# A change to a kernel

A Trainium2 kernel in Tile. Each change is traced through the code before it is run; then its result is given, and at the end why.

## The inputs

From the reference program:

~~~python
D_MODEL = 2048
BATCH = 1
SEQ = 256
DEPTH = 1
HEAD_DIM = 64
N_MIXERS = 4
GROUP_WIDTH = D_MODEL // N_MIXERS
N_HEADS = GROUP_WIDTH // HEAD_DIM
NSA_KV_HEADS = 2
NSA_GQA = N_HEADS // NSA_KV_HEADS
CMP_LEN = 32
CMP_STRIDE = 16
SLC_LEN = 64
SLC_TOP = 16
WINDOW = 512
FORCE_BONUS = 1.0e3
N_BUCKETS = 32
MAX_DISTANCE = 1024
CONV_W = 3
CHUNK = 128
Q_BLOCK = 128
D_FF = -(-8 * D_MODEL // (3 * 256)) * 256
NEG_INF = -1.0e30
A_Q_COLS = N_HEADS * HEAD_DIM
A_KV_COLS = 6 * NSA_KV_HEADS * HEAD_DIM
A_GATE_COLS = 3 * N_HEADS
B_COLS = 3 * GROUP_WIDTH
C_COLS = 2 * GROUP_WIDTH
D_COLS = 3 * GROUP_WIDTH
SPLIT_POINTS = (A_Q_COLS, A_Q_COLS + A_KV_COLS, A_Q_COLS + A_KV_COLS + A_GATE_COLS, A_Q_COLS + A_KV_COLS + A_GATE_COLS + B_COLS, A_Q_COLS + A_KV_COLS + A_GATE_COLS + B_COLS + C_COLS)
W_IN_COLS = SPLIT_POINTS[-1] + D_COLS
DEPTH_2 = 2
GRID_W = 64
N_MIXERS_2 = 2
BLOCK_Q = 128
ROPE_THETA = 10000.0
RMS_EPS = 1e-6
LN_EPS = 1e-5
A_HEADS = 16
A_KV_HEADS = 4
def setup_inputs(seed=0):
    out = dict(first_inputs(seed))
    for name, value in second_inputs(seed + 1).items():
        if name != "x":
            out[name + "_2"] = value
    return out
def setup_inputs(seed=0):
    import zlib
    import numpy as np
    out = dict(_drawn_inputs(seed))
    spreads = {}
    factors = {'q_gain': 4.786, 'k_gain': 4.59, 'attn_q_gain_2': 23.227, 'attn_k_gain_2': 25.2}
    for name, (base, spread) in spreads.items():
        noise = np.random.default_rng([zlib.crc32(name.encode()), seed]).standard_normal(out[name].shape)
        drawn = base * np.exp(spread * noise) if base else spread * noise
        out[name] = __import__('jax').numpy.asarray(drawn.astype(out[name].dtype))
    for name, factor in factors.items():
        out[name] = (out[name] * factor).astype(out[name].dtype)
    return out
~~~

## The kernel

This version passes the check below. Parts that the changes do not touch are left out, as marked.

~~~python
import math
from contextlib import ExitStack
import numpy as np
import concourse.bass as bass
import concourse.tile as tile
from concourse import mybir
F32 = mybir.dt.float32
F32R = mybir.dt.float32r
I32 = mybir.dt.int32
AF = mybir.ActivationFunctionType
OP = mybir.AluOpType
AX = mybir.AxisListType
PSUM = bass.MemoryType.PSUM
DRAM = bass.MemoryType.DRAM
P = 128
T = 256
D = 2048
KT = D // P
FF = 5632
HFF = FF // P // 2
NCMP = 15
NEG = -1.0e30
ALPHA = 4.0 ** 0.25
SA = 3
WFB = 4
LAG = 1
GT = [f"B{k}" for k in range(6, 16)] + [f"A{k}" for k in range(6)]
NT = [f"A{k}" for k in range(6, 16)] + [f"B{k}" for k in range(6)]
HEAD = [i + 4 * g for i in range(4) for g in range(2)]
ar = np.arange
def plan():
    allk = [ar(P) + P * k for k in range(KT)]
    J = []
    def job(stage, kind, rows, tiles, kc, tag):
        J.append(dict(stage=stage, kind=kind, rows=rows, tiles=tiles, kc=kc, tag=tag))
    w = "w_in"
    kv = lambda i, g: 512 + i * 128 + g * 64 + ar(64)
    cat = np.concatenate
    job("a", "T", allk, [(w, cat([kv(0, g), kv(1, g)])) for g in range(2)], 4, "kcvc")
    job("a", "N", allk, [(w, cat([HEAD[c] * 64 + ar(64) for c in range(8)]))], 2, "aq")
    kwg = cat([kv(2, 0), kv(2, 1), kv(4, 0), kv(4, 1)]
              + [1280 + ar(8) * 3 + j for j in range(3)])
    job("a", "N", allk, [(w, kwg)], 3, "ak")
    job("a", "N", allk, [(w, cat([kv(3, 0), kv(3, 1), kv(5, 0), kv(5, 1)]))], 4, "av")
    B0, C0, D0 = 1304, 2840, 3864
    def dqk(i):
        job("a", "T", allk, [(w, D0 + 128 * i + ar(P)), (w, D0 + 512 + 128 * i + ar(P))], 4, ("dqk", i))
    for i in range(4):
        dqk(i)
        J[-1]["raw"] = i == 1
    job("a", "N", allk, [(w, D0 + 1024 + ar(512))], 2, "dv")
    job("a", "N", allk, [(w, C0 + 512 + ar(512))], 2, "cv")
    job("a", "N", allk, [(w, C0 + ar(512))], 2, "cu")
    for i in range(4):
        job("a", "T", allk, [(w, B0 + 512 + 128 * i + ar(P)), (w, B0 + 1024 + 128 * i + ar(P))], 4, ("bch", i))
        if i % 2:
            job("a", "T", allk, [(w, B0 + 128 * j + ar(P)) for j in (i - 1, i)], 4, ("bb", i - 1))
    perm = mix_perm()
    mixk = [perm[P * k:P * k + P] for k in range(KT)]
    for m in range(4):
        job("b", "T", mixk, [("w_out", P * (4 * m + j) + ar(P)) for j in range(4)], 2, ("wo", m))
    def pair(ff):
        return [("w_ffn_gate", P * ff + ar(P)), ("w_ffn_up", P * ff + ar(P))]
    for h in range(2):
        f0 = h * HFF
        js = list(range(f0, f0 + HFF))
        if h == 0:
            job("c", "T", allk, pair(js[0]) + pair(js[1]), 2, ("gu", js[0], 2))
            js = js[2:]
        for f in js:
            job("c", "T", allk, pair(f), 4, ("gu", f, 1))
        rows = [P * (f0 + f) + ar(P) for f in range(HFF)]
        for m in range(4):
            job("c", "T", rows, [("w_ffn_down", P * (4 * m + j) + ar(P)) for j in range(4)], 2, ("dn", h, m))
    w = "attn_w_in_2"
    job("d", "N", allk, [(w, 2048 + ar(512)), (w, 2560 + ar(512))], 1, "kv")
    gt = lambda a: [(w, 3072 + P * j + ar(P)) for j in (a, a + 1)]
    qn = lambda j: job("d", "N", allk, [(w, 512 * j + ar(512))], 2, ("q", j))
    for q, gs in ((0, (0,)), (1, (2,)), (2, (4,)), (3, (6, 8, 10, 12, 14))):
        qn(q)
        for g in gs:
            job("d", "T", allk, gt(g), 4, ("g", g))
    for m in range(4):
        job("d", "T", allk, [("attn_w_out_2", P * (4 * m + j) + ar(P)) for j in range(4)], 2, ("ao", m))
    w = "ret_w_in_2"
    a64 = ar(64)
    def rt(base):
        return [(w, cat([base + a64, base + 128 + a64])), (w, cat([base + 64 + a64, base + 192 + a64]))]
    def rg(h):
        for j in (0, 2):
            job("e", "T", allk, [(w, 8192 + 512 * h + P * (j + z) + ar(P)) for z in range(2)], 4, ("rg", h, j))
    for h in range(8):
        if h == 0:
            job("e", "T", allk, rt(256 * h) + rt(2048 + 256 * h), 2, ("rqk", h, 0))
        else:
            job("e", "T", allk, rt(256 * h), 4, ("rqk", h, 0))
            job("e", "T", allk, rt(2048 + 256 * h), 4, ("rqk", h, 2))
        job("e", "N", allk, [(w, 4096 + 512 * h + ar(512))], 2, ("rv", h))
        if 1 <= h <= 6:
            rg(h - 1)
    rg(6)
    rg(7)
    rows = [P * k + ar(P) for k in range(32)]
    for m in range(4):
        job("e", "T", rows, [("ret_w_out_2", P * (4 * m + j) + ar(P)) for j in range(4)], 2, ("ro", m))
    return J
def mix_perm():
    a = np.concatenate([HEAD[c] * 64 + ar(64) for c in range(8)])
    return np.concatenate([a, 1536 + ar(512), 1024 + ar(512), 512 + ar(512)])
def units(jobs):
    off, out = {}, []
    for j in jobs:
        st = j["stage"]
        nc_ = sum(len(t[1]) for t in j["tiles"])
        K = len(j["rows"])
        sizes = [(min(j["kc"], K - c) * nc_, False) for c in range(0, K, j["kc"])]
        if j.get("raw"):
            sizes = [z for n in sizes for z in (n, (1024, True))]
        j["u0"] = len(out)
        for n, raw in sizes:
            assert n <= 1024
# ... lines 122 to 125 left out
def shape_consts():
# ... lines 127 to 153 left out
    def inv_freq(half):
        e = -(ar(0, half, 2).astype(np.float32)) / np.float32(half)
        return np.power(np.float32(10000.0), e).astype(np.float32)
# ... lines 157 to 160 left out
    sgn = np.tile(np.repeat([-1.0, 1.0], 32), 2).astype(one)
    lay = lambda a: a.reshape(2, P, 128).transpose(1, 0, 2).reshape(P, 256)
    c["acos"] = lay(np.cos(ang))
    c["asin"] = lay(np.sin(ang) * sgn)
# ... lines 165 to 172 left out
def pack_inputs(inp):
# ... lines 174 to 176 left out
    W = {"w_in": f["w_in"][0], "w_out": f["w_out"][0], "w_ffn_gate": f["w_ffn_gate"][0],
# ... lines 178 to 181 left out
    for j in jobs:
# ... lines 183 to 185 left out
        for name, cc in j["tiles"]:
# ... lines 187 to 197 left out
        K = len(j["rows"])
# ... lines 199 to 238 left out
    def __init__(self, period):
        self.tasks = []
        self.acc = 0.0
        self.period = period
    def add(self, gen):
        t = [gen, 1, True, None]
        self.tasks.append(t)
        return t
# ... lines 247 to 259 left out
    def adv(self, ns):
        self.acc += ns
        while self.acc >= self.period:
            self.acc -= self.period
            for t in list(self.tasks):
                t[1] -= 1
                if t[1] <= 0 and t[2] and not (t[3] is not None and t[3][2]):
                    self.step(t)
    def drain(self, *ts):
        for t in ts:
            while t[2]:
                self.step(t)
    def drain_all(self):
        while self.tasks:
            for q in list(self.tasks):
                if q[2]:
                    self.step(q)
class XS:
    def __init__(self, S, n=16):
        self.S, self.t, self.by = S, [None] * n, {}
    def __getitem__(self, k):
        while self.t[k] is None:
            self.S.step(self.by[k])
        return self.t[k]
def body(tc, a, out, stop=None, dbg=None):
    nc = tc.nc
    PE, ACT, V, G = nc.tensor, nc.scalar, nc.vector, nc.gpsimd
    jobs = plan()
    us, _ = units(jobs)
    jq = list(jobs)
    S = Sched(650.0)
    top = ExitStack()
    pc = top.enter_context(tc.tile_pool(name="pc", bufs=1))
    pw = top.enter_context(tc.tile_pool(name="pw", bufs=4))
    pxs = top.enter_context(tc.tile_pool(name="pxs", bufs=1))
    pst = top.enter_context(tc.tile_pool(name="pst", bufs=4, space=PSUM))
    psm = top.enter_context(tc.tile_pool(name="psm", bufs=4))
    top.enter_context(tc.manual_schedule())
    wf, wh, wl = {}, {}, {}
    pos = dict(ld=0, sp=0, lo=0, u=0)
    def load(to):
        while pos["ld"] < min(len(us), to):
            q = pos["ld"]
            st, o, n, raw = us[q]
            wf[q] = pw.tile([P, 1024], F32, name="wf", tag="wf", bufs=WFB)
            nc.sync.dma_start(wf[q][:, :n], a["w_" + st][o:o + P * n].rearrange("(p n) -> p n", p=P))
            pos["ld"] += 1
    def prefetch(to):
        to = min(len(us), to)
        while pos["sp"] < to:
            load(pos["sp"] + WFB)
            q = pos["sp"]
            st, o, n, raw = us[q]
            if not raw:
                wh[q] = pw.tile([P, 1024], F32R, name="wh", tag="wh", bufs=4)
                ACT.activation(wh[q][:, :n], wf[q][:, :n], AF.Copy)
            pos["sp"] += 1
        low(to - LAG)
    def low(to):
        while pos["lo"] < to:
            q = pos["lo"]
            st, o, n, raw = us[q]
            if not raw:
                wl[q] = pw.tile([P, 1024], F32R, name="wl", tag="wl", bufs=4)
                V.tensor_tensor(wl[q][:, :n], wf[q][:, :n], wh[q][:, :n].bitcast(F32), OP.subtract)
                del wf[q]
            pos["lo"] += 1
    def next_unit(hold=False):
        u = pos["u"]
        if not hold:
            prefetch(u + SA + 1 + any(us[q][3] for q in range(u, min(u + SA, len(us)))))
        low(u + 1)
        load(u + WFB + SA + 1)
        pos["u"] += 1
        if us[u][3]:
            return wf.pop(u), None
        return wh.pop(u), wl.pop(u)
    banks = dict(n=0, pools=[(pst, "st")] * 4)
    def st():
        p, tag = banks["pools"][banks["n"] % len(banks["pools"])]
        banks["n"] += 1
        return p.tile([P, 512], F32, name="st", tag=tag)
    def more_banks(pool, n):
        banks["pools"] = [(pst, "st")] * 4 + [(pool, f"sx{i}") for i in range(n)]
        banks["n"] = 0
    def job_T(j, xs, evac, tail=1, raw=None, one=False, ext=False):
        K, nt, kc = len(j["rows"]), len(j["tiles"]), j["kc"]
        ps = [st() for _ in range(nt)]
        nch = -(-K // kc)
        for c in range(nch - tail + 1):
            w, ks = {}, []
            for cc in range(c, nch if c == nch - tail else c + 1):
                k0 = cc * kc
                kn = min(kc, K - k0)
                h, l = next_unit(tail > 1 and cc == nch - 1)
                hv = h[:, :kn * nt * P].rearrange("p (k m) -> p k m", k=kn)
                lv = l[:, :kn * nt * P].rearrange("p (k m) -> p k m", k=kn)
                for k in range(kn):
                    ks.append(k0 + k)
                    w[k0 + k] = hv[:, k], lv[:, k]
            if c == nch - tail:
                order = [(m, k) for m in range(nt) for k in ks]
            else:
                order = [(m, k) for k in ks for m in range(nt)]
            rw = next_unit()[0] if raw else None
            for n, (m, kk) in enumerate(order):
                x = xs[kk]
                hv, lv = w[kk]
                if raw:
                    raw(rw, c, n)
                cs = slice(m * P, m * P + P)
                if ext:
                    PE.matmul(ps[m][:, :T + 4], hv[:, cs], x[:, :T + 4], start=kk == 0, stop=False)
                    PE.matmul(ps[m][:, :T], hv[:, cs], x[:, T + 4:], start=False, stop=False)
                    PE.matmul(ps[m][:, :T + 2], lv[:, cs], x[:, :T + 2], start=False, stop=kk == K - 1)
                    if kk == K - 1:
                        evac(m, ps[m])
                    S.adv(340)
                    continue
                if one:
                    PE.matmul(ps[m][:, :T], hv[:, cs], x[:, :T], start=kk == 0, stop=False)
                    PE.matmul(ps[m][:, :T], hv[:, cs], x[:, T:], start=False, stop=False)
                else:
                    PE.matmul(ps[m], hv[:, cs], x, start=kk == 0, stop=False)
                PE.matmul(ps[m][:, :T], lv[:, cs], x[:, :T], start=False, stop=kk == K - 1)
                if kk == K - 1:
                    evac(m, ps[m])
                S.adv(325)
    def job_N(j, xs, evac):
        K, kc = len(j["rows"]), j["kc"]
        ns = [len(t[1]) for t in j["tiles"]]
        tot = sum(ns)
        ps = [[st() for _ in range(2)] for _ in ns]
        for k0 in range(0, K, kc):
            kn = min(kc, K - k0)
            h, l = next_unit()
            for k in range(kn):
                kk = k0 + k
                x = xs[kk]
                o = k * tot
                for m, n in enumerate(ns):
                    for tt in range(2):
                        xh = x[:, tt * P:tt * P + P]
                        xl = x[:, T + tt * P:T + tt * P + P]
                        p = ps[m][tt][:, :n]
                        PE.matmul(p, xh, h[:, o:o + n], start=kk == 0, stop=False)
                        PE.matmul(p, xh, l[:, o:o + n], start=False, stop=False)
                        PE.matmul(p, xl, h[:, o:o + n], start=False, stop=kk == K - 1)
                        if kk == K - 1:
                            evac(m, tt, ps[m][tt])
                        S.adv(650 * n / 512)
                    o += n
    def take():
        return jq.pop(0)
    def small(w=1, dt=F32):
        return psm.tile([P, w], dt, name="sm", tag=f"sm{w}", bufs=10 if w <= 2 else 4)
    def rsqrt(dst, src, mul, add, w, np_=P):
        t = small(w)[:np_]
        if mul is None:
            v = src
        else:
            v = small(w)[:np_]
            V.tensor_scalar(v, src, mul, add, OP.mult, OP.add)
        V.tensor_scalar(dst.bitcast(I32), v.bitcast(I32), -0.5, float(0x5F3759DF), OP.mult, OP.add)
        for _ in range(3):
            V.tensor_tensor(t, dst, v, OP.mult)
            V.scalar_tensor_tensor(t, t, -0.5, dst, OP.mult, OP.mult)
            V.scalar_tensor_tensor(dst, t, 1.5, dst, OP.add, OP.mult)
    def newx(n, k):
        return xtile(f"{n}{k}", F32R)
    def xtile(t, dt):
        if t in GT:
            return pxs.tile([P, 516], dt, name="x" + t[0], tag="x" + t)[:, :512]
        return pxs.tile([P, 512], dt, name="x" + t[0], tag="x" + t)
    def newg(k):
        return pxs.tile([P, 516], F32R, name="xg", tag="x" + GT[k])
    def split(x, src, g=None):
        if g is None:
            ACT.activation(x[:, :T], src, AF.Copy)
            yield 1
            V.tensor_tensor(x[:, T:], src, x[:, :T].bitcast(F32), OP.subtract)
        else:
            ACT.activation(x[:, :T], src, AF.Copy, scale=g)
            yield 1
            V.scalar_tensor_tensor(x[:, T:], src, g, x[:, :T].bitcast(F32), OP.mult, OP.subtract)
    def put(xs, n, k, src, g=None):
        def gen():
            x = newx(n, k)
            yield from split(x, src, g)
            xs.t[k] = x
        xs.by[k] = S.add(gen())
    def run(gen):
        for _ in gen:
            pass
    def col_sums(pp, tag, tiles):
        pcs = pp.tile([P, 512], F32, name="pcs", tag=tag)
        z = 0
        for t in tiles:
            for tt in range(2):
                PE.matmul(pcs[:, z:z + 1], t[:, tt * P:tt * P + P], ones[:, 0:1], start=True, stop=True)
                z += 1
        return pcs
    def rms_rows(pp, tag, ss, n, rc, dg, dst):
        ps = col_sums(pp, tag, [ss])
        yield 1
        rsqrt(rc, ps[:, :2], 1.0 / n, 1e-6, 2)
        for z in range(2):
            V.tensor_scalar(dg[:, z * P:z * P + P], ident, rc[:, z:z + 1], None, OP.mult)
        yield 5
        pb = pp.tile([P, 512], F32, name="pb", tag=tag)
        PE.matmul(pb[:, :T], ones, dg, start=True, stop=True)
        ACT.activation(dst, pb[:, :T], AF.Copy)
    NVEC = 7 * 16 + 2 + 12 + 8 + 16
    vec = pc.tile([P, NVEC], F32, name="vec")
    ident = pc.tile([P, P], F32, name="ident")
    ones = pc.tile([P, P], F32, name="ones")
    lgd = pc.tile([P, 16], F32, name="lgd")
    V.memset(ones, 1.0)
    deps = pc.tile([P, 1], F32, name="deps")
# ... lines 479 to 484 left out
    dexp = vec[:, 134:150]
    xA, xB = XS(S), XS(S)
    p12, p1 = ExitStack(), ExitStack()
    q1 = p12.enter_context(tc.tile_pool(name="q1", bufs=1))
    pm = p1.enter_context(tc.tile_pool(name="pm", bufs=1, space=PSUM))
    pd = p1.enter_context(tc.tile_pool(name="pd", bufs=1, space=DRAM))
    s2 = lambda name, shape=(P, 512), dt=F32: q1.tile(list(shape), dt, name=name, tag="s2", bufs=30)
    s1 = lambda name, shape=(P, T): q1.tile(list(shape), F32, name=name, tag="s1", bufs=12)
    mA = lambda: pm.tile([P, 512], F32, name="mA", tag="mA", bufs=2)
    mB = lambda: pm.tile([P, 512], F32, name="mB", tag="mB", bufs=1)
    def load_x(order):
        r = []
        for z in range(8):
            t = s2("xr", (P, 2, T))
            nc.sync.dma_start(t, a["xT"][z])
            r += [t[:, 0], t[:, 1]]
            order(z)
        return r
    ACT.dma_start(vec, a["vecs"])
    load(1)
    xr = load_x(lambda z: load((z + 1) // 2 + 1))
    G.dma_start(ident, a["ident"])
    NC1 = 128 * 3 + 8 + 2 + 30
    c1 = q1.tile([P, NC1], F32, name="c1")
    G.dma_start(c1, a["c1"])
    v1 = q1.tile([P, 96], F32, name="v1")
# ... lines 511 to 514 left out
    nones = q1.tile([P, P], F32, name="nones")
    V.memset(nones, -1.0)
    R1 = q1.tile([P, T], F32, name="R1")
    R1c = q1.tile([P, 2], F32, name="R1c")
    prefetch(1)
    for k in range(16):
        x = newx("A", k)
        run(split(x, xr[k], g1[:, k:k + 1]))
        xA.t[k] = x
        if k % 4 == 3 and k < 12:
            prefetch(k // 4 + 2)
# ... lines 526 to 541 left out
    def bias_task():
# ... lines 543 to 552 left out
        d0 = pd.tile([8, 512], F32, name="d0")
        G.dma_start(d0, rb[:8, :])
        yield 7
        dr = pd.tile([P, 8 * 512], F32, name="dr")
        s0 = d0[:]
        G.dma_start(dr, bass.AP(tensor=s0.tensor, offset=s0.offset, ap=[[0, P], [1, 8 * 512]]))
# ... lines 559 to 567 left out
    def ev_sum(p, mk=s1):
        t = mk("evt")
        ACT.activation(t, p[:, T:], AF.Copy)
        s = mk("evs")
        V.tensor_tensor(s, p[:, :T], t, OP.add)
        return s
    def ev_nat(L, n, nm, mk):
        def f(m, tt, p):
            S.drain(tN1)
            L[tt] = mk(nm)
            ACT.activation(L[tt][:, :n], p[:, :n], AF.Copy, scale=R1c[:, tt:tt + 1])
        return f
    zT = s2("zT", (P, 2, T))
    zb = q1.tile([P, 2, NCMP, 32], F32, name="zb")
    zs = {}
    def ev_kcvc(m, p):
        zs[m] = ev_sum(p)
        if m:
            S.add(zb_task())
    def zb_task():
        yield tN1
        for g in range(2):
            G.tensor_tensor(zT[:, g, :], zs[g], R1, OP.mult)
        for g in range(2):
            base = zT[:, g, :]
            ov = bass.AP(tensor=base.tensor, offset=base.offset, ap=[base.ap[0], [16, NCMP], [1, 32]])
            G.tensor_tensor(zb[:, g], ov, posc[:, None, :].to_broadcast([P, NCMP, 32]), OP.add)
# ... lines 595 to 599 left out
    def gelu2(x, w, mk, e=G):
        q = mk("gq")[:, :w]
        e.tensor_tensor(q, x, x, OP.mult)
        yield 1
        V.tensor_scalar(q, q, 0.044715, 1.0, OP.mult, OP.add)
        yield 1
        e.tensor_tensor(q, q, x, OP.mult)
        yield 5
        ACT.activation(q, q, AF.Tanh, scale=math.sqrt(2.0 / math.pi))
        yield 2
        V.scalar_tensor_tensor(q, q, 1.0, x, OP.add, OP.mult)
        return q
# ... lines 612 to 643 left out
    def task_A():
# ... lines 645 to 678 left out
        for tt in range(2):
# ... lines 680 to 713 left out
            po = pm.tile([P, 512], F32, name="mO", tag="mO", bufs=1)
# ... lines 715 to 717 left out
            W = P * nkt
# ... lines 719 to 770 left out
    gate = [pc.tile([P, 24], F32, name=f"gate{tt}") for tt in range(2)]
    gq8 = pc.tile([P, 1], F32, name="gq8")
# ... lines 773 to 807 left out
    def ev_dqk(i):
        def f(m, p):
            s = ev_sum(p)
            G.tensor_tensor(dqk[m][i // 2][:, i % 2, :], s, R1, OP.mult)
        return f
    job_T(take(), xA, ev_dqk(0))
    ph = mB()
    def cmp(w, c, n):
        PE.matmul(ph[:, :30], w[:, n * P:n * P + P], zb[:, :, :, 8 * c + n], start=c + n == 0, stop=c == 3 and n == 7)
    job_T(take(), xA, ev_dqk(1), raw=cmp)
# ... lines 818 to 842 left out
        def post(pt, lb, dview):
            V.tensor_tensor(lb, lb, pt, OP.add)
            yield 1
            ACT.activation(lb, lb, AF.Exp)
            yield 1
            d = dview(lb)
            G.tensor_tensor(d, d, mlt[:, None, :].to_broadcast([P, d.shape[1], P]), OP.mult)
# ... lines 850 to 852 left out
        pend = None
# ... lines 854 to 899 left out
    def sg_task():
        yield 10
        for z in range(2):
            G.tensor_tensor(sg[z], sg[z], tril[:, None, :].to_broadcast([P, 4, P]), OP.mult)
# ... lines 904 to 928 left out
    bacc = q1.tile([P, T], F32, name="bacc")
    R1q = q1.tile([P, T], F32, name="R1q")
# ... lines 931 to 933 left out
    def by_task(i, c, h):
        zp = q1.tile([P, T + 2], F32, name="zp", tag="zp", bufs=1)
# ... lines 936 to 947 left out
    def ev_bch(i):
        def f(m, p):
            bch[m] = ev_sum(p)
            if m == 1:
                tBy[i] = S.add(by_task(i, bch[0], bch[1]))
        return f
    def ev_bb(i0):
        def f(m, p):
            i = i0 + m
            s = ev_sum(p)
            S.drain(tBy[i])
            last = i == 3
            r = braw[i // 2][:, i % 2, :]
            e = V if last else G
            e.tensor_tensor(r, s, zy[i], OP.mult)
            if nb[0] == 0:
                e.tensor_tensor(bacc, r, r, OP.mult)
            else:
                q = s1("bq")
                e.tensor_tensor(q, r, r, OP.mult)
                e.tensor_tensor(bacc, bacc, q, OP.add)
            nb[0] += 1
# ... lines 970 to 989 left out
        xB.by[k] = (tA, tD, tC)[k // 4]
    for k in range(12, 16):
        xB.by[k] = tB
    acc2 = q1.tile([P, T], F32, name="acc2")
    def sq_acc(k):
        if k == 0:
            G.tensor_tensor(acc2, xr[k], xr[k], OP.mult)
        else:
            q = s1("accq")
            ACT.activation(q, xr[k], AF.Square)
            G.tensor_tensor(acc2, acc2, q, OP.add)
    def ev_wo(mm):
        def f(m, p):
            k = 4 * mm + m
            V.tensor_tensor(xr[k], p[:, :T], xr[k], OP.add)
            V.tensor_tensor(xr[k], p[:, T:], xr[k], OP.add)
            def gen():
                yield 1
                x = newx("A", k)
                yield from split(x, xr[k], g2[:, k:k + 1])
                xA2.t[k] = x
                yield 3
                sq_acc(k)
            xA2.by[k] = S.add(gen())
        return f
    xA2 = XS(S)
    if dbg is not None and "mix" in dbg:
        for k in range(16):
            dump_t = q1.tile([P, 512], F32, name="dmp", tag="dmp", bufs=1)
# ... lines 1019 to 1027 left out
    xr = load_x(lambda z: None)
# ... lines 1029 to 1032 left out
    pm = p2.enter_context(tc.tile_pool(name="pm2", bufs=1, space=PSUM))
# ... lines 1034 to 1047 left out
    R2 = q1.tile([P, T], F32, name="R2")
    def norm2():
        for k in range(16):
            yield xA2.by[k]
        yield 2
        yield from rms_rows(pm, "m", acc2, D, small(2), t1("dg"), R2)
# ... lines 1054 to 1056 left out
        def f(m, p):
            S.drain(tN2)
            s = ev_sum(p, t1)
            j = f0 + m // 2 - h * HFF
            def gate():
                G.tensor_tensor(s, s, R2, OP.mult)
                yield 2
                ACT.activation(s, s, AF.Silu)
                yield 1
                G.tensor_tensor(s, s, R2, OP.mult)
            def up(tg, gs):
                yield 1
                yield tg
                V.tensor_tensor(s, s, gs, OP.mult)
                x = s2("act", (P, 512), F32R)
                yield 1
                yield from split(x, s)
                act.t[j] = x
            if m % 2 == 0:
                sg[0] = (S.add(gate()), s)
            else:
                act.by[j] = S.add(up(*sg[0]))
        return f
    def ev_dn(h, mm):
        def f(m, p):
            k = 4 * mm + m
            V.tensor_tensor(xr[k], p[:, :T], xr[k], OP.add)
            V.tensor_tensor(xr[k], p[:, T:], xr[k], OP.add)
            if h:
                put(x2, "B", k, xr[k])
        return f
# ... lines 1088 to 1138 left out
    class LN:
        tag = "m"
        NS = 4
        def __init__(self, pool, x, pair, done=None):
            self.base = pool
            t = lambda n: pool.tile([P, T], F32, name=n, tag=n)
            self.c, self.s, self.q = t("lnc"), t("lns"), t("lnq")
            self.x, self.pair, self.done = x, pair, done
            self.tpre = S.add(self.pre())
        def pools(self, pool, pp):
            self.pool, self.pp = pool, pp
        def pre(self):
            for k in range(16):
# ... lines 1152 to 1156 left out
                if k % 2:
                    t = self.base.tile([P, T], F32, name="lnt", tag="lnt", bufs=3)
# ... lines 1159 to 1163 left out
        def begin(self):
            self.task = S.add(self.shift())
        def shift(self):
            yield 5
            pb = self.pp.tile([P, 512], F32, name="lp", tag=self.tag)
# ... lines 1169 to 1179 left out
        def add(self, k):
            if k >= self.NS:
                S.add(self.stat(k))
            elif k == 0:
                G.tensor_copy(self.c, xr[k])
            else:
                G.tensor_tensor(self.c, self.c, xr[k], OP.add)
        def head(self):
            self.ps = self.pp.tile([P, 512], F32, name="pcs", tag=self.tag)
            for tt in range(2):
                PE.matmul(self.ps[:, 2 + tt:3 + tt], ones, deps, start=tt == 0, stop=False,
                          skip_group_check=True)
        def stat(self, k):
# ... lines 1193 to 1196 left out
            elif k < 14 or self.done:
                sq = self.base.tile([P, T], F32, name="lnt", tag="lnt", bufs=3)
# ... lines 1199 to 1209 left out
            else:
                sq = self.pool.tile([P, T], F32, name="lnu", tag=f"lnu{k}")
# ... lines 1212 to 1217 left out
        def sums(self, s, q, last):
            for z, t in ((0, s), (2, q)):
                for tt in range(2):
                    PE.matmul(self.ps[:, z + tt:z + tt + 1], t[:, tt * P:tt * P + P], ones[:, 0:1],
                              start=False, stop=last, skip_group_check=True)
        def finish(self):
# ... lines 1224 to 1231 left out
            dg = self.pool.tile([P, 512], F32, name="lndg", tag="lndg")
            rm = self.pool.tile([P, T], F32, name="lnrm", tag="lnrm")
            pb = self.pp.tile([P, 512], F32, name="lpb", tag=self.tag + "b")
# ... lines 1235 to 1247 left out
            pn = self.pp.tile([P, 512], F32, name="lpn", tag=self.tag)
            PE.matmul(pn[:, :T], ones, dg[:, T:], start=True, stop=True)
            self.rm = pb[:, :T], rm, pn[:, :T]
    def ev_res(ln, mm):
        def f(m, p):
            k = 4 * mm + m
            S.drain(ln.tpre)
            if k >= ln.NS:
                S.drain(ln.task)
            V.tensor_tensor(xr[k], p[:, :T], xr[k], OP.add)
            if mm < 3 or ln.done:
                V.tensor_tensor(xr[k], p[:, T:], xr[k], OP.add)
            ln.add(k)
        return f
    p3l, p3 = ExitStack(), ExitStack()
    pln = p3l.enter_context(tc.tile_pool(name="pln", bufs=1))
    q3 = p3.enter_context(tc.tile_pool(name="q3", bufs=1))
    pm = p3.enter_context(tc.tile_pool(name="pm3", bufs=1, space=PSUM))
    more_banks(pm, 0)
    w2 = lambda name, shape=(P, 512), dt=F32: q3.tile(list(shape), dt, name=name, tag="w2", bufs=13)
    w1 = lambda name: q3.tile([P, T], F32, name=name, tag="w1", bufs=6)
    mT = lambda: pm.tile([P, 512], F32, name="mT", tag="mT", bufs=1)
    mS = lambda: pm.tile([P, 512], F32, name="mS", tag="mS", bufs=1)
    mP = lambda: pm.tile([P, 512], F32, name="mP", tag="mP", bufs=1)
    mO = lambda: pm.tile([P, 512], F32, name="mO", tag="mO", bufs=1)
    cs = w2("cs", (P, 2, 2, P))
# ... lines 1274 to 1276 left out
    rope = q3.tile([P, 4, 2, P], F32, name="rope")
    for z in range(4):
        G.tensor_tensor(rope[:, z], cs[:, z % 2], gr[:, z:z + 1, :].to_broadcast([P, 2, P]), OP.mult)
    kTh = q3.tile([P, 4, T], F32R, name="kTh")
    kTl = q3.tile([P, 4, T], F32R, name="kTl")
    vh = q3.tile([P, 2, 512], F32R, name="vh")
    vl = q3.tile([P, 2, 512], F32R, name="vl")
    raw = {}
    def ev_kv(m, tt, p):
        if m == 0:
            raw[("k", tt)] = w2("kraw")
            ACT.activation(raw[("k", tt)], p, AF.Copy)
        else:
            ACT.activation(vh[:, tt], p, AF.Copy)
            V.tensor_tensor(vl[:, tt], p, vh[:, tt].bitcast(F32), OP.subtract)
    def ev_q(j):
        def f(m, tt, p):
            raw[(j, tt)] = w2("qraw")
            ACT.activation(raw[(j, tt)], p, AF.Copy)
        return f
# ... lines 1297 to 1333 left out
    def og_task(h, o):
        s = sl.pop(h)
        V.scalar_tensor_tensor(s, o, 0.5, s, OP.mult, OP.mult)
        x = newx("A", h)
        yield 10
        yield from split(x, s)
        og.t[h] = x
    osb = {}
    def heads():
        s1_, s2_ = {}, {}
        for n in range(18):
# ... lines 1345 to 1366 left out
            if n < 16:
# ... lines 1368 to 1371 left out
                for tt in range(2):
                    o = slice(tt * P, tt * P + P)
                    PE.matmul(pv[:, tt], qh[:, m, o], kTh[:, j], start=True, stop=False)
                    PE.matmul(pv[:, tt], qh[:, m, o], kTl[:, j], start=False, stop=False)
                    PE.matmul(pv[:, tt], ql[:, m, o], kTh[:, j], start=False, stop=True)
            if pt is not None:
                ph_, pl_ = w2("ph", (P, 2, T), F32R), w2("pl", (P, 2, T), F32R)
# ... lines 1379 to 1384 left out
            if pt is not None:
                V.tensor_tensor(pl_, pv1, ph_.bitcast(F32), OP.subtract)
                s2_[n - 1] = (ph_, pl_)
            yield 1
# ... lines 1389 to 1407 left out
    def ev_g(j0):
        def f(m, p):
            h = j0 + m
            t = w1("evt")
            ACT.activation(t, p[:, T:], AF.Copy)
            s = q3.tile([P, T], F32, name="sl", tag="sl", bufs=8)
            V.tensor_tensor(s, p[:, :T], t, OP.add)
            def gen():
                yield 2
                ACT.activation(t, s, AF.Tanh, scale=0.5)
                yield 8
                V.scalar_tensor_tensor(s, t, 1.0, s, OP.add, OP.mult)
                sl[h] = s
                if h in osb:
                    yield from og_task(h, osb.pop(h))
                else:
                    og.by[h] = tH
            og.by[h] = S.add(gen())
        return f
    job_N(take(), x2, ev_kv)
    tK = S.add(qk_task("k", 1, kTh, kTl, None, True))
    tH = None
    while jq[0]["tag"][0] in ("q", "g"):
        j = take()
        if j["tag"][0] == "q":
            z = j["tag"][1]
            job_N(j, x2, ev_q(z))
            S.drain(tK)
            qT3[z] = (q3.tile([P, 4, T], F32R, name="qh", tag="qh", bufs=2),
                      q3.tile([P, 4, T], F32R, name="ql", tag="ql", bufs=2),
                      q3.tile([P, 4, 2], F32, name="rs", tag="rs", bufs=2))
            tQ[z] = S.add(qk_task(z, 0, *qT3[z], False))
            if z == 0:
                tH = S.add(heads())
        else:
            job_T(j, x2, ev_g(j["tag"][1]))
    def pair0(k):
        if k in (0, 14):
            return pln.tile([P, 512], F32, name="xr", tag=f"xr{k}")
        return pxs.tile([P, 512], F32, name="xr", tag=f"xB{k // 2 - 1}")
    xg, x3 = XS(S), XS(S)
    def gain(k):
        if k >= 10:
            yield 4
        x = newg(k)
        g = lng[0][:, k:k + 1]
        ACT.activation(x[:, :T], xr[k], AF.Copy, scale=g)
        G.tensor_copy(x[:, T:T + 4], cgb[:, k])
        yield 2
        V.scalar_tensor_tensor(x[:, T + 4:], xr[k], g, x[:, :T].bitcast(F32), OP.mult, OP.subtract)
        xg.t[k] = x
    def gain_by(k):
        xg.by[k] = S.add(gain(k))
        if k == 15:
            tap.append(S.add(norm0()))
            tap.append(S.add(apply0()))
        yield 1
    ln0 = LN(pln, x2, pair0, gain_by)
    job_T(take(), og, ev_res(ln0, 0), 2)
    S.drain_all()
    p3.close()
    p3 = ExitStack()
    q3 = p3.enter_context(tc.tile_pool(name="q3b", bufs=1))
    pm = p3.enter_context(tc.tile_pool(name="pm3b", bufs=1, space=PSUM))
    more_banks(pm, 2)
    ln0.pools(q3, pm)
    cgb = q3.tile([P, 16, 4], F32R, name="cgb")
    for z, v in enumerate((lng[0], lnb[0])):
        ACT.activation(cgb[:, :, z], v, AF.Copy)
        V.tensor_tensor(cgb[:, :, 2 + z], v, cgb[:, :, z].bitcast(F32), OP.subtract)
    tap = []
    def norm0():
        yield 4
        ln0.head()
        ln0.sums(ln0.s, ln0.q, True)
        yield 1
        yield from ln0.finish()
    def apply0():
        yield tap[0]
        rm = ln0.rm
        for z in range(2):
            G.tensor_tensor(xr[z], xr[z], rm[1], OP.mult)
        pend = []
        for k in range(16):
            if k + 2 < 16:
                G.tensor_tensor(xr[k + 2], xr[k + 2], rm[1], OP.mult)
            V.tensor_tensor(xr[k], xr[k], rm[2], OP.add)
            x = xtile(NT[k], F32R)
            y = q3.tile([P, T], F32, name="lny", tag="lny", bufs=4)
            g, o = lng[0][:, k:k + 1], lnb[0][:, k:k + 1]
            ACT.activation(x[:, :T], xr[k], AF.Identity, scale=g, bias=o)
            if k % 3 == 1:
                V.tensor_scalar(y, xr[k], g, o, OP.mult, OP.add)
            else:
                ACT.activation(y, xr[k], AF.Identity, scale=g, bias=o)
            pend.append((k, x, y))
            while len(pend) > (0 if k == 15 else 1):
                kk, px, py = pend.pop(0)
                (G if kk % 3 == 1 else V).tensor_tensor(px[:, T:], py, px[:, :T].bitcast(F32), OP.subtract)
                x3.t[kk] = px
            yield 1 + (k % 3 > 0)
    ln0.begin()
    for mm in range(1, 4):
        job_T(take(), og, ev_res(ln0, mm), 2)
    while len(xg.by) < 16:
        for t in list(S.tasks):
            S.step(t)
    for k in range(16):
        x3.by[k] = tap[1]
# ... lines 1517 to 1519 left out
    if stop == "x3":
        p3.close()
        p3l.close()
        top.close()
        return
    qkr, vhl, onT = {}, {}, {}
    spare = [0]
    def xa_tile(name, shape=(P, 512)):
        spare[0] += 1
        t = xtile(GT[spare[0] % 16], F32)
        return t[:, :shape[1]] if len(shape) == 2 else t.rearrange("p (a t) -> p a t", a=shape[1])
    def ev_first(m, p):
        w, s = m // 2, m % 2
        if s == 0:
            qkr[(0, w)] = xa_tile("qkr", (P, 2, T))
        S.drain(tap[0])
        gb = small(2)
        V.tensor_reduce(gb, p[:, T:T + 4].rearrange("p (a b) -> p b a", a=2), AX.X, OP.add)
        q = qkr[(0, w)][:, s]
        V.tensor_tensor(q, p[:, :T], ln0.rm[1], OP.mult)
        V.scalar_tensor_tensor(q, ln0.rm[2], gb[:, 0:1], q, OP.mult, OP.add)
        ACT.activation(q, q, AF.Identity, bias=gb[:, 1:2])
    def ev_rqk(h, m0, mk):
        def f(m, p):
            w, s = (m + m0) // 2, (m + m0) % 2
            if s == 0:
                qkr[(h, w)] = mk("qkr", (P, 2, T))
            t = mk("evt")[:, :T]
            ACT.activation(t, p[:, T:], AF.Copy)
            V.tensor_tensor(qkr[(h, w)][:, s], p[:, :T], t, OP.add)
        return f
    job_T(take(), xg, ev_first, ext=True)
    more_banks(pm, 0)
    p4o, p4 = ExitStack(), ExitStack()
    def phase4():
        nonlocal pog, q4, pm, m1, m2, rc_, rsn
        S.drain_all()
        p3.close()
        p3l.close()
        pog = p4o.enter_context(tc.tile_pool(name="pog", bufs=1))
        q4 = p4.enter_context(tc.tile_pool(name="q4", bufs=1))
        pm = p4.enter_context(tc.tile_pool(name="pm4", bufs=1, space=PSUM))
        c4 = q4.tile([P, 512 + 512 + T + 512], F32, name="c4")
        G.dma_start(c4, a["c4"])
        m1, m2 = c4[:, 0:512], c4[:, 512:1024]
        rc_, rsn = c4[:, 1024:1280], c4[:, 1280:1792]
        tRo[0] = S.add(task_rope(0))
    pog = q4 = m1 = m2 = rc_ = rsn = None
    r2 = lambda name, shape=(P, 512), dt=F32: q4.tile(list(shape), dt, name=name, tag="r2", bufs=12)
    r1 = lambda name: q4.tile([P, T], F32, name=name, tag="r1", bufs=5)
    og = XS(S, 32)
    def newog(k):
        if k < 16:
            return xtile(GT[k], F32R)
        return pog.tile([P, 512], F32R, name="og", tag=f"og{k}")
    def ev_rv(h):
        def f(m, tt, p):
            if (h, tt) == (0, 0):
                phase4()
            if tt == 0:
                vhl[h] = (q4.tile([P, 2, 512], F32R, name="vh", tag="vh", bufs=1),
                          q4.tile([P, 2, 512], F32R, name="vl", tag="vl", bufs=1))
            hi, lo = vhl[h]
            ACT.activation(hi[:, tt], p, AF.Copy)
            V.tensor_tensor(lo[:, tt], p, hi[:, tt].bitcast(F32), OP.subtract)
        return f
    def ev_rg(h, j):
        def f(m, p):
            jj = j + m
            t, s = r1("evt"), r1("gs")
            ACT.activation(t, p[:, T:], AF.Copy)
            V.tensor_tensor(s, p[:, :T], t, OP.add)
            def gen():
                yield 2
                ACT.activation(t, s, AF.Tanh, scale=0.5)
                yield 2
                V.scalar_tensor_tensor(s, t, 1.0, s, OP.add, OP.mult)
                yield tR[h]
                V.scalar_tensor_tensor(s, onT[h][:, jj], 0.5, s, OP.mult, OP.mult)
                x = newog(4 * h + jj)
                yield 3
                yield from split(x, s)
                og.t[4 * h + jj] = x
            og.by[4 * h + jj] = S.add(gen())
        return f
    rq = {}
    def task_rope(h):
        if h == 0:
            yield 8
        xs_ = [qkr.pop((h, w)) for w in range(2)]
        ms = []
        for x in xs_:
            m = r2("rm", (P, 2, T))
            G.tensor_tensor(m, x[:, ::-1], rsn.rearrange("p (a t) -> p a t", a=2), OP.mult)
            V.tensor_tensor(x, x, rc_[:, None, :].to_broadcast([P, 2, T]), OP.mult)
            ms.append(m)
            yield 1
        dm = q4.tile([P, 2, T], F32, name="dm", tag="dm", bufs=1)
        df = dm.rearrange("p a t -> p (a t)")
        V.tensor_scalar(df, m1, lgd[:, h:h + 1], None, OP.mult)
        V.scalar_tensor_tensor(df, m2, lgd[:, 8 + h:9 + h], df, OP.mult, OP.add)
        yield 1
        V.tensor_tensor(xs_[0], xs_[0], ms[0], OP.add)
        ACT.activation(df, df, AF.Exp)
        yield 2
        res = [(r2("rh", (P, 2, T), F32R), r2("rl", (P, 2, T), F32R)) for _ in range(2)]
        V.tensor_tensor(xs_[1], xs_[1], ms[1], OP.add)
        ACT.activation(res[0][0], xs_[0], AF.Copy)
        yield 1
        V.tensor_tensor(res[0][1], xs_[0], res[0][0].bitcast(F32), OP.subtract)
        ACT.activation(res[1][0], xs_[1], AF.Copy)
        yield 2
        V.tensor_tensor(res[1][1], xs_[1], res[1][0].bitcast(F32), OP.subtract)
        yield 8
        (qh, ql), (kh, kl) = res
        ps = pm.tile([P, 512], F32, name="mS", tag="mS", bufs=1)
        pv = ps.rearrange("p (a t) -> p a t", a=2)
        for st_ in range(2):
            i = 0
            o = slice(st_ * P, st_ * P + P)
            for jj in range(2):
                for l, r in ((kh, qh), (kh, ql), (kl, qh)):
                    PE.matmul(pv[:, st_], l[:, jj, o], r[:, jj], start=i == 0, stop=i == 5)
                    i += 1
            yield 1
        ph_, pl_ = r2("ph", (P, 2, T), F32R), r2("pl", (P, 2, T), F32R)
        V.scalar_tensor_tensor(dm, pv, 0.0625, dm, OP.mult, OP.mult)
        yield 1
        ACT.activation(ph_, dm, AF.Copy)
        yield 1
        V.tensor_tensor(pl_, dm, ph_.bitcast(F32), OP.subtract)
        rq[h] = (ph_, pl_)
        yield 1
    def task_pv(h):
        yield 2
        yield tRo[h]
        ph_, pl_ = rq.pop(h)
        vh_, vl_ = vhl.pop(h)
        onT[h] = q4.tile([P, 4, T], F32, name="onT", tag="onT", bufs=2)
        on, pos_ = [], []
        mv, r = small(4), small(2)
        yield 2
        for tt in range(2):
            po = pm.tile([P, 512], F32, name="mO", tag="mO", bufs=2)
# ... lines 1664 to 1676 left out
        for tt in range(2):
            x = r2("on")
            V.tensor_scalar(x, pos_[tt], mv[:, 2 * tt:2 * tt + 1], r[:, tt:tt + 1], OP.subtract, OP.mult)
            on.append(x)
        yield 10
        for tt in range(2):
            pt = pm.tile([P, 512], F32, name="mT", tag="mT", bufs=1)
# ... lines 1684 to 1687 left out
            yield 5
    tRo, tR = {}, {}
    while jq[0]["tag"][0] != "ro":
        j = take()
        tg = j["tag"]
        h = tg[1]
        if tg[0] == "rqk":
            job_T(j, x3, ev_rqk(h, tg[2], lambda n, shape=None: r2(n, shape) if shape else r1(n)))
            if tg[2]:
                tRo[h] = S.add(task_rope(h))
# ... lines 1698 to 1704 left out
    q5 = p4o.enter_context(tc.tile_pool(name="q5", bufs=1))
    pm = p4o.enter_context(tc.tile_pool(name="pm5", bufs=1, space=PSUM))
    more_banks(pm, 2)
    ln1 = LN(q5, x3, lambda k: q5.tile([P, 512], F32, name="xr", tag=f"yr{k}"))
    ln1.pools(q5, pm)
    for mm in range(4):
        job_T(take(), og, ev_res(ln1, mm), 2, one=mm == 3)
# ... lines 1712 to 1723 left out
        ACT.activation(xr[k], xr[k], AF.Identity, scale=lng[1][:, k:k + 1], bias=lnb[1][:, k:k + 1])
# ... lines 1725 to 1727 left out
_NAMES = ["x", "w_in", "w_out", "norm_mix", "norm_ffn", "q_gain", "k_gain", "cmp_pos", "cmp_w1", "cmp_w2",
# ... lines 1729 to 1731 left out
def kernel(**inputs):
    import concourse.bacc as bacc
    from concourse.bass_utils import run_bass_kernel_spmd
    arrays = pack_inputs({k: inputs[k] for k in _NAMES})
    nc = bacc.Bacc("TRN2", target_bir_lowering=False, num_devices=1)
    aps = {k: nc.dram_tensor(f"in_{k}", v.shape, mybir.dt.from_np(v.dtype), kind="ExternalInput").ap()
           for k, v in arrays.items()}
    out = nc.dram_tensor("out_0_dram", (D, T), F32, kind="ExternalOutput").ap()
    with tile.TileContext(nc) as tc:
        body(tc, aps, out)
    r = run_bass_kernel_spmd(nc, [{f"in_{k}": v for k, v in arrays.items()}], core_ids=[0])
    return np.ascontiguousarray(r.results[0]["out_0_dram"].T)[None]
~~~

## The check

Each version is built for the chip and then run in the instruction-level simulator with its race detector on. The run must end, and the outputs must be finite and agree with the reference within bounds. A version can fail by a data race, a semaphore race, a deadlock, NaN or inf, wrong values, a read of memory that it has not written, or a refusal by the build. The simulator fills memory that was never written with NaN and refuses most reads of bytes that still belong to an earlier tile. Tile gives a tile its slot at its first write; tiles of one tag take their slots in the order in which the code first writes them, while other ready work may be reordered; a deadlock over slots is found when the kernel is built. The race detector takes semaphore waits and drains, with what follows from them, as order. Queue order serves between TensorE's matmuls and transposes, except in the row-tile case below; on another engine it does not order a compute instruction's write after an earlier compute instruction's read, whatever the distance. It also counts as data races, when nothing orders them, two engines on one PSUM bank and 32-partition quadrant, reads included; two matmuls from different row tiles of one tiling mode into one bank and quadrant; and two Pool instructions in which different Q7 cores both read or both write the same 16 partitions, the cores being counted from each operand's start partition. A wait on an engine's compute instruction covers its earlier compute instructions. Most reads of SBUF or PSUM bytes last written under another tensor's name are refused, padding included.

## Change 1, to the kernel above

~~~diff
--- before.py
+++ after.py
@@ -24,8 +24,6 @@
 SA = 3
 WFB = 4
 LAG = 1
-GT = [f"B{k}" for k in range(6, 16)] + [f"A{k}" for k in range(6)]
-NT = [f"A{k}" for k in range(6, 16)] + [f"B{k}" for k in range(6)]
 HEAD = [i + 4 * g for i in range(4) for g in range(2)]
 ar = np.arange
 def plan():
@@ -93,8 +91,11 @@
         if h == 0:
             job("e", "T", allk, rt(256 * h) + rt(2048 + 256 * h), 2, ("rqk", h, 0))
         else:
-            job("e", "T", allk, rt(256 * h), 4, ("rqk", h, 0))
+            if h > 1:
+                job("e", "T", allk, rt(256 * h), 4, ("rqk", h, 0))
             job("e", "T", allk, rt(2048 + 256 * h), 4, ("rqk", h, 2))
+        if h == 0:
+            job("e", "T", allk, rt(256), 4, ("rqk", 1, 0))
         job("e", "N", allk, [(w, 4096 + 512 * h + ar(512))], 2, ("rv", h))
         if 1 <= h <= 6:
             rg(h - 1)
@@ -370,7 +371,7 @@
                 cs = slice(m * P, m * P + P)
                 if ext:
                     PE.matmul(ps[m][:, :T + 4], hv[:, cs], x[:, :T + 4], start=kk == 0, stop=False)
-                    PE.matmul(ps[m][:, :T], hv[:, cs], x[:, T + 4:], start=False, stop=False)
+                    PE.matmul(ps[m][:, :T], hv[:, cs], x[:, T + 4:2 * T + 4], start=False, stop=False)
                     PE.matmul(ps[m][:, :T + 2], lv[:, cs], x[:, :T + 2], start=False, stop=kk == K - 1)
                     if kk == K - 1:
                         evac(m, ps[m])
@@ -426,13 +427,7 @@
             V.scalar_tensor_tensor(t, t, -0.5, dst, OP.mult, OP.mult)
             V.scalar_tensor_tensor(dst, t, 1.5, dst, OP.add, OP.mult)
     def newx(n, k):
-        return xtile(f"{n}{k}", F32R)
-    def xtile(t, dt):
-        if t in GT:
-            return pxs.tile([P, 516], dt, name="x" + t[0], tag="x" + t)[:, :512]
-        return pxs.tile([P, 512], dt, name="x" + t[0], tag="x" + t)
-    def newg(k):
-        return pxs.tile([P, 516], F32R, name="xg", tag="x" + GT[k])
+        return pxs.tile([P, 512], F32R, name=f"x{n}", tag=f"x{n}{k}")
     def split(x, src, g=None):
         if g is None:
             ACT.activation(x[:, :T], src, AF.Copy)
@@ -1447,14 +1442,12 @@
         return pxs.tile([P, 512], F32, name="xr", tag=f"xB{k // 2 - 1}")
     xg, x3 = XS(S), XS(S)
     def gain(k):
-        if k >= 10:
-            yield 4
-        x = newg(k)
+        x = q3.tile([P, 528], F32R, name="xg", tag=f"xg{k}")
         g = lng[0][:, k:k + 1]
         ACT.activation(x[:, :T], xr[k], AF.Copy, scale=g)
         G.tensor_copy(x[:, T:T + 4], cgb[:, k])
         yield 2
-        V.scalar_tensor_tensor(x[:, T + 4:], xr[k], g, x[:, :T].bitcast(F32), OP.mult, OP.subtract)
+        V.scalar_tensor_tensor(x[:, T + 4:2 * T + 4], xr[k], g, x[:, :T].bitcast(F32), OP.mult, OP.subtract)
         xg.t[k] = x
     def gain_by(k):
         xg.by[k] = S.add(gain(k))
@@ -1492,20 +1485,20 @@
             if k + 2 < 16:
                 G.tensor_tensor(xr[k + 2], xr[k + 2], rm[1], OP.mult)
             V.tensor_tensor(xr[k], xr[k], rm[2], OP.add)
-            x = xtile(NT[k], F32R)
+            x = newx("B", (k + 6) % 16)
             y = q3.tile([P, T], F32, name="lny", tag="lny", bufs=4)
             g, o = lng[0][:, k:k + 1], lnb[0][:, k:k + 1]
             ACT.activation(x[:, :T], xr[k], AF.Identity, scale=g, bias=o)
-            if k % 3 == 1:
-                V.tensor_scalar(y, xr[k], g, o, OP.mult, OP.add)
+            if k % 2:
+                G.tensor_scalar(y, xr[k], g, o, OP.mult, OP.add)
             else:
                 ACT.activation(y, xr[k], AF.Identity, scale=g, bias=o)
             pend.append((k, x, y))
-            while len(pend) > (0 if k == 15 else 1):
+            while len(pend) > (0 if k == 15 else 1 if k < 3 else 2):
                 kk, px, py = pend.pop(0)
-                (G if kk % 3 == 1 else V).tensor_tensor(px[:, T:], py, px[:, :T].bitcast(F32), OP.subtract)
+                V.tensor_tensor(px[:, T:], py, px[:, :T].bitcast(F32), OP.subtract)
                 x3.t[kk] = px
-            yield 1 + (k % 3 > 0)
+            yield 2 + (k % 3 > 0)
     ln0.begin()
     for mm in range(1, 4):
         job_T(take(), og, ev_res(ln0, mm), 2)
@@ -1526,16 +1519,15 @@
     spare = [0]
     def xa_tile(name, shape=(P, 512)):
         spare[0] += 1
-        t = xtile(GT[spare[0] % 16], F32)
-        return t[:, :shape[1]] if len(shape) == 2 else t.rearrange("p (a t) -> p a t", a=shape[1])
-    def ev_first(m, p):
+        return pxs.tile(list(shape), F32, name=name, tag=f"xA{spare[0] % 16}")
+    def ev_first(h, m, p):
         w, s = m // 2, m % 2
         if s == 0:
-            qkr[(0, w)] = xa_tile("qkr", (P, 2, T))
+            qkr[(h, w)] = xa_tile("qkr", (P, 2, T))
         S.drain(tap[0])
         gb = small(2)
         V.tensor_reduce(gb, p[:, T:T + 4].rearrange("p (a b) -> p b a", a=2), AX.X, OP.add)
-        q = qkr[(0, w)][:, s]
+        q = qkr[(h, w)][:, s]
         V.tensor_tensor(q, p[:, :T], ln0.rm[1], OP.mult)
         V.scalar_tensor_tensor(q, ln0.rm[2], gb[:, 0:1], q, OP.mult, OP.add)
         ACT.activation(q, q, AF.Identity, bias=gb[:, 1:2])
@@ -1548,7 +1540,8 @@
             ACT.activation(t, p[:, T:], AF.Copy)
             V.tensor_tensor(qkr[(h, w)][:, s], p[:, :T], t, OP.add)
         return f
-    job_T(take(), xg, ev_first, ext=True)
+    for h in range(2):
+        job_T(take(), xg, lambda m, p: ev_first(h, m, p), ext=True)
     more_banks(pm, 0)
     p4o, p4 = ExitStack(), ExitStack()
     def phase4():
@@ -1570,7 +1563,7 @@
     og = XS(S, 32)
     def newog(k):
         if k < 16:
-            return xtile(GT[k], F32R)
+            return newx("A", k)
         return pog.tile([P, 512], F32R, name="og", tag=f"og{k}")
     def ev_rv(h):
         def f(m, tt, p):
@@ -1605,7 +1598,9 @@
     rq = {}
     def task_rope(h):
         if h == 0:
-            yield 8
+            yield 6
+        else:
+            yield tRo[h - 1]
         xs_ = [qkr.pop((h, w)) for w in range(2)]
         ms = []
         for x in xs_:
~~~

### Trace

1. Hunks, in order.
 - `GT`/`NT` go.
 - `plan` moves the q tiles of head 1 (`("rqk", 1, 0)`) to just after head 0's job.
 - The ext matmul reads `x[:, T + 4:2 * T + 4]`.
 - `newx` becomes a plain [P,512] `pxs` tile; `xtile` and `newg` go.
 - `gain` puts `xg` in `q3` tags `xg0..15`, width 528, with no initial delay.
 - `apply0` puts x3 in `xB{(k+6)%16}`, computes odd-k `y` on Pool, keeps a deeper `pend` and does all subtractions on V.
 - `xa_tile` uses `xA{spare%16}`.
 - `ev_first` takes `h`; two ext jobs run.
 - `newog` uses `xA{k}`; `task_rope` waits on `tRo[h-1]`.

2. Job order. Stage e now starts rqk0 (4 tiles, kc 2), rqk(1,0) (2 tiles, kc 4), rv0, rqk(1,2), rv1, rg(0,0), rg(0,2). The `for h in range(2)` loop takes exactly the first two, so the next job is rv0. A unit of rqk(1,0) is 4·256 = 1024 columns, within `assert n <= 1024`. For h > 1 the old pair of jobs remains. The packing lines of `pack_inputs` and `units` are partly left out; the printed part walks the same job list.

3. Does the lambda capture a stale `h`? `job_T` calls `evac(m, ps[m])` synchronously, before the loop moves on, so the first pass sees 0 and the second 1. In the second, m = 0 and 1 give w = 0, s = 0 and 1, and fill both halves of `qkr[(1, 0)]`. The rqk(1,2) job, with m0 = 2, fills `qkr[(1, 1)]` through `ev_rqk`. `task_rope(1)` pops both keys, and both exist.

4. Arithmetic of the second ext job. `xg` carries g·x plus four columns from `cgb`: g hi, b hi, g lo, b lo. The `"p (a b) -> p b a"` view sums hi and lo, leaving W·g in `gb[:, 0]` and W·b in `gb[:, 1]`. Then q = p·rm1 + rm2·gb0 + gb1, which does not depend on the head. Values agree.

5. Bytes of `xg`. ACT writes 0..255, Pool 256..259, V 260..515. Reads are 0..259, 260..515 and 0..257. Columns 516..527 are never read, so no unwritten read arises.

6. Which `q3` does `gain` see? The name is read when the generator runs. `gain` also uses `cgb`, which exists only after the pool `q3b` has been opened. In job mm = 0, `ln.add(k)` for k < 4 only copies or accumulates, and `ln0.begin()` comes later. So `q3b` it is. That pool closes in `phase4()`, called at rv0's evacuation with (h, tt) = (0, 0), after both ext jobs have issued every read of `xg`.

7. Space. `xg` adds 16·2112 = 33792 bytes. Printed `q3b` tiles otherwise are `cgb` 256, `lndg` 2048, `lnrm` 1024, `lny` 4096 and a few `lnu` of 1024: about 43 KB. The closed `q3` held `w2` 26624, `w1` 6144, `rope` 4096, `kTh`/`kTl`/`vh`/`vl` 16384, `sl` 8192, `qh`/`ql` 16384: about 77.8 KB beside the same outer pools. `pxs` also shrinks. Fits.

8. x3 slots. k = 0..9 take `xB6..xB15`, last holding x2. `ev_res` does `S.drain(ln.tpre)`, so the rebuild tasks that use x2 are issued long before `apply0`. k = 10..15 take `xB0..xB5`, which `pair0` gave to xr[2..13]: k = 10 takes the slot of xr[2], xr[3], and k = 15 that of xr[12], xr[13]. Their last reads are the x and `y` computations of iterations 3 and 13. The pending entries hold `y` and `px`, not `xr`. No slot cycle.

9. Could `apply0` overwrite xr[15] in place before `gain(15)` has read it? `gain(15)` is added before `norm0`, and needs a first step and then `yield 2`; `norm0` yields 4 and more before `apply0` may pass `yield tap[0]`. If `S.drain(tap[0])` in `ev_first` hurries `norm0`, the matmul on `xs[15]` has already forced `gain(15)` to its end. Removing the old `yield 4` only brings the reads forward.

10. `pend` and `lny` (4 buffers). k = 0 no pop, k = 1 pops 0, k = 2 pops 1, k = 3 none, k = 4 pops 2, onward one each, k = 15 pops all. At most three `y` are live, so four slots suffice, and every `x3.t[kk]` is set.

11. `G.tensor_scalar(y, xr[k], g, o, ...)`: `y` and `xr` are SBUF tiles; `g` and `o` come from `lng`/`lnb`, whose definitions are left out but which the old `V.tensor_scalar` and ACT took as [P,1] scalars. The Trainium skill's GPSIMD page bars PSUM only, and says core k works on its own 16 partitions; the printed operands cover all 128, so successive Pool operations map cores alike. The consumer on V is a tracked tile dependency.

12. `xA` reuse. The stage-d `og` tiles there are consumed by the three later ao jobs before the ext jobs start. `spare` goes 1, 2, 3: `xA1`, `xA2` for head 0, `xA3` for head 1's q. Later `newog(1..3)` writes these tags. Question: can og[3] be issued before `task_rope(1)` reads `xA3`? Ticks are 650 ns: rqk(1,2) gives about 16, rv1 about 32. `task_rope(0)` starts at phase4 and needs about 26; `task_rope(1)` then begins inside rv1 and finishes with `qkr` some 7 ticks on. og[3] comes only after rg(0,0) and rg(0,2), another 32 ticks. Closed by the job order and the `yield tR[h]` in `ev_rg`.

13. `yield tRo[h - 1]`: for h = 1, `tRo[0]` was set in `phase4`; later ones were set by the loop. The chain points only backwards, so it has no cycle. r2 occupancy at `task_rope(1)`: ph/pl 2, `on` 2, `qkr(1,1)` 1, rm 2, rh/rl 4 = 11 of 12; rm dies before the new ph/pl.

14. PSUM banks. `more_banks(pm, 2)` sets n = 0; three ao jobs use 12, so rqk0 takes the four `st` and rqk(1,0) takes `sx0`, `sx1`, last used by ao and already evacuated. `more_banks(pm, 0)` follows, and `pm` closes after `ev_first` has read them. `ln0.rm[2]` in PSUM is read by V in `apply0` and `ev_first` before that close.

15. Weighing. No printed line yields a failure. The riskiest new access is head 1's q in `xA3` against og[3]; the job order puts that write well after the rope read. The left-out parts of `step` and `task_pv` keep some doubt over slots. The forecast is a pass.

Verdict before the run: it passes the check (chance of passing: 86 in 100).

### Result

The version passed the check.

## Why change 1 passed

A near version deadlocked:

~~~text
DeadlockException: Deadlock detected!
Tile dm_15459 (needed by I-15460, InstTensorScalarPtr from kernel.py::1612) is waiting for a slot of tag 'dm' (without tag= or offset=, a tile's tag is its name) of pool 'q4' (bufs=1); all of that tag's slots are held by dm_15365.
Tile wf_15442 (needed by I-15443, InstDMACopy from kernel.py::306) is waiting for a slot of tag 'wf' (without tag= or offset=, a tile's tag is its name) of pool 'pw' (bufs=4); all of that tag's slots are held by wf_15325, wf_15347, wf_15380, wf_15410.
If the tiles on a line above must be live at the same time, raise bufs= for their tag or give some of them another tag.
  line 1733, in kernel: with tile.TileContext(nc) as tc:
~~~

From that version to this one:

~~~diff
--- before.py
+++ after.py
@@ -1600,4 +1600,6 @@
         if h == 0:
             yield 6
+        else:
+            yield tRo[h - 1]
         xs_ = [qkr.pop((h, w)) for w in range(2)]
         ms = []
~~~

`dm` has one slot: `tag="dm", bufs=1`. `task_rope` writes it with `V.tensor_scalar(df, m1, ...)` and last reads it in `V.tensor_tensor(pl_, dm, ...)`. The body runs under `tc.manual_schedule()`, so the order in which tasks emit code matters.

`phase4` starts `task_rope(0)` near the end of rv0. Counting `yield 6`, its yields up to the last `dm` read total 26. Change 1 moved rqk(1,0) ahead of rv0, so only rqk(1,2) remains before `task_rope(1)` is added: 32 steps of 325 ns, 16 ticks of 650. Its first step comes a tick after that and two yields precede its `dm` write, so head 1 would write `dm` at about tick 19 to 21, before head 0's last reads are emitted. Before the change both q and k jobs stood there, 32 ticks, against 28 with `yield 8`.

`yield tRo[h - 1]` holds head 1 until head 0's task has ended. Without it, the message shows `dm_15459` waiting on `dm_15365` at an `InstTensorScalarPtr`, likely these two heads' tiles. The `wf` line is likely a consequence. The message shows that all slots of the tag are held; the rule is that a write waiting for such a slot deadlocks when, under the manual schedule, the holder's last read is emitted behind it on the same engine. The tick counts come from the code.

On a chip. No chip run of this version is shown, and a pass in the simulator leaves that open.

The trace in hindsight. The forecast was right, but the deciding risk was only brushed. Step 13 credits `yield tRo[h - 1]` with "no cycle" and counts `r2`; it never names the one-slot `dm`. Step 12 holds the needed numbers, 16 ticks against 26, and uses them only for `xA3`.

Step 12 is false in "Closed by the job order and the `yield tR[h]`": for og[3] h is 0, and no printed line makes `tR[0]` wait for `task_rope(1)`; the job order alone separates them. Its "some 7 ticks" recounts as 8 yielded for the last `qkr` read and 6 for `xA3`.

Step 7 is false in "a few `lnu` of 1024": `ln0` is built with `gain_by` as `done`, so `elif k < 14 or self.done` keeps it from the printed `lnu` branch, and the printed `q3b` tiles come to about 41 KB, which still fits. The other counts checked hold: 33792 bytes, 77.8 KB, bank indices, `pend`. The `r2` and slot doubts of steps 13 and 15, which rest partly on the left-out `step` and `task_pv`, are settled for the build.

To carry over. When a change moves a job from between two tasks that share a `bufs=1` tag under a manual schedule, count ticks from the first task's start to its last read of the tile and to the second task's first write, or find the wait that orders them.
